# A change to a kernel

A Trainium2 kernel in raw Bass. Each change is traced through the code before it is run; then its result is given, and at the end why.

## The inputs

From the reference program:

~~~python
D_MODEL = 2048
BATCH = 1
SEQ = 256
DEPTH = 1
DEC_BATCH = 8
DEC_SEQ = 8
PAST_LEN = 1024
PAGE_SIZE = 128
HEAD_DIM = 64
A_HEADS = 16
A_PATTERNS = ((128, 1), (512, 4), (2048, 16))
A_WIN = max(w for w, _ in A_PATTERNS)
B_HEADS = 16
B_KV_HEADS = 2
B_GROUP = B_HEADS // B_KV_HEADS
B_WIN = 128
A_WIDTH = A_HEADS * HEAD_DIM
B_WIDTH = B_HEADS * HEAD_DIM
B_KV_WIDTH = B_KV_HEADS * HEAD_DIM
MIX_WIDTH = A_WIDTH + B_WIDTH
IN_WIDTH = 3 * A_WIDTH + B_WIDTH + 2 * B_KV_WIDTH
ATTN_SCALE = HEAD_DIM ** -0.5
N_BUCKETS = 32
MAX_EXACT = N_BUCKETS // 2
MAX_DISTANCE = A_WIN
MEM_LEN = 256
MEM_HEADS = 4
MEM_HEAD_DIM = 128
MEM_WIDTH = MEM_HEADS * MEM_HEAD_DIM
PEER_HEADS = 8
PEER_NKEYS = 128
PEER_EXPERTS = PEER_NKEYS * PEER_NKEYS
PEER_DKEY = 256
PEER_TOPK = 16
TOKEN_BLOCK = 128
BLK = 128
EPS = 1e-6
kernel_name = "hybrid_dilated_swa_peer_decoder_step"
~~~

The reference program's inputs, by name, type and shape:

~~~text
x_prompt: float32 [1, 256, 2048]
x_sample: float32 [8, 8, 2048]
cache_a_k: float32 [1, 8, 1024, 16, 64]
cache_a_v: float32 [1, 8, 1024, 16, 64]
cache_b_k: float32 [1, 8, 128, 2, 64]
cache_b_v: float32 [1, 8, 128, 2, 64]
cache_mem_k: float32 [1, 8, 256, 4, 128]
cache_mem_v: float32 [1, 8, 256, 4, 128]
mem_prompt: float32 [1, 256, 2048]
ln_mix: float32 [1, 2048]
w_in: float32 [1, 2048, 4352]
ln_a_out: float32 [1, 1024]
ln_b_out: float32 [1, 1024]
w_out: float32 [1, 2048, 2048]
b_sinks: float32 [1, 16]
rel_bias: float32 [32, 32]
ln_cross: float32 [1, 2048]
ln_mem: float32 [1, 2048]
w_cq: float32 [1, 2048, 512]
w_ckv: float32 [1, 2048, 1024]
w_co: float32 [1, 512, 2048]
ln_ffn: float32 [1, 2048]
w_pq: float32 [1, 2048, 2048]
sub_keys_1: float32 [1, 128, 128]
sub_keys_2: float32 [1, 128, 128]
expert_u: float32 [1, 16384, 2048]
expert_v: float32 [1, 16384, 2048]
ln_final: float32 [2048]
~~~

## The kernel

This version passes the check below. Parts that the changes do not touch are left out, as marked.

~~~python
import math
from contextlib import ExitStack
import numpy as np
import concourse.bass as bass
from concourse import mybir
F32 = mybir.dt.float32
U32 = mybir.dt.uint32
ALU = mybir.AluOpType
ACT = mybir.ActivationFunctionType
AX_X = mybir.AxisListType.X
P = 128
D = 2048
KT = D // P
NP_TOK, NS_TOK = 256, 64
NT = NP_TOK + NS_TOK
REQ, QPR = 8, 8
HEADS, DH = 16, 64
SCALE = DH ** -0.5
PAST = 1024
MEM, MEM_HEADS, MEM_DH = 256, 4, 128
MEM_SCALE = MEM_DH ** -0.5
EPS = 1e-6
NEG = -1e30
T_QA, T_KA, T_QB, T_KB, T_VA, T_VB, T_IN = 0, 8, 16, 24, 25, 33, 34
VW = 9 * P
USED = 768
FIRST = 256
NEWK = NS_TOK
SW = NEWK + USED
WIN = 15 * QPR
C_MEM, C_IN, C_OUT, C_CQ, C_CO, C_PQ, C_END = 0, 8, 42, 58, 62, 66, 82
WR_N = 4
PH, PK, NKEY = 8, 16, 128
SLOTS = PH * PK
W_IN, W_OUT, W_CQ, W_CO, W_PQ, W_END = 8, 42, 58, 62, 78, 94
RING = 4
def build(nc, d):
    with ExitStack() as ctx:
        def sem(name):
            return ctx.enter_context(nc.semaphore(name))
        def region(name, words):
            return ctx.enter_context(nc.sbuf_tensor(name, [P, words], F32))
        CST = region("CST", 776)
        XT = region("XT", KT * NT)
        WR = region("WR", WR_N * D)
        HT = region("HT", KT * NT)
        QK = region("QK", T_IN * NT)
        VO = region("VO", 3 * VW + KT * NT)
        KV = region("KV", 8 * SW + 6 * 1024)
        VB = region("VB", REQ * P)
        cst_at = [0]
        def const(n):
            cst_at[0] += n
            return CST[:, cst_at[0] - n:cst_at[0]]
        ident, ones = const(P), const(P)
        gains = const(5 * KT)
        G_MIX, G_MEM, G_CROSS, G_FFN, G_AB = (gains[:, i * KT:(i + 1) * KT] for i in range(5))
        sink_prompt, sink_sample = const(HEADS), const(1)
        iota16 = const(PK)
        pair_sel = const(64)
        sub_keys = const(2 * NKEY)
        n_host_const = cst_at[0]
        eps = const(1)
        stat = const(80)
# ... lines 65 to 67 left out
        VT = VO[:, 0:3 * VW].rearrange("p (t w) -> p t w", t=3)
        OT = VO[:, 3 * VW:3 * VW + KT * NT]
# ... lines 70 to 80 left out
        VTF = QK[:, T_VA * NT:T_IN * NT]
# ... lines 82 to 107 left out
        qp = QK[:, 0:KT * 384].rearrange("p (f t) -> p f t", f=KT)
# ... lines 109 to 117 left out
        exp_f = tk[:, 1536:1792]
        eidx_f = tk[:, 1792:1920]
        gexp = [g.rearrange("p (h k) -> p h k", h=PH) for g in (tk[:, 1920:2048], VB[:, 768:896], VB[:, 896:1024])]
        eidx = tk[:, 2048:2432].bitcast(U32).rearrange("p (t s) -> p t s", t=3)
        gate = VB[:, 0:384].rearrange("p (t s) -> p t s", t=3)
        dots = VB[:, 384:768].rearrange("p (t s) -> p t s", t=3)
        pair_gate, pair_idx = tk[:, 2432:2496], tk[:, 2496:2560].bitcast(U32)
        h_tok = [VO[:, t * D:(t + 1) * D] for t in range(3)]
        g_row = VO[:, 3 * D:4 * D]
        u_ring = [KV[:, r * D:(r + 1) * D] for r in range(RING)]
        v_ring = [WR[:, r * D:(r + 1) * D] for r in range(RING)]
        diag = [HT[:, r * P:(r + 1) * P] for r in range(RING)]
        bank = [ctx.enter_context(nc.psum_tensor(f"bank{i}", [P, 512], F32))[:, :] for i in range(4)]
        big = ctx.enter_context(nc.psum_tensor("big", [P, 2048], F32))[:, :]
        bank += [big[:, i * 512:(i + 1) * 512] for i in range(4)]
        s_const, s_memx, s_x, s_tab = sem("consts_in"), sem("mem_in"), sem("x_in"), sem("tables_in")
        s_mask, s_kb, s_vb = sem("mask_in"), sem("kb_in"), sem("vb_in")
        s_w = [sem(f"chunk_in{i}") for i in range(WR_N)]
        s_used = sem("chunk_used")
        s_eps = sem("eps_set")
        s_sq, s_sqadd, s_ss = sem("squares"), sem("squares_added"), sem("square_sums")
        s_rms, s_rs, s_h = sem("rms"), sem("inv_rms"), sem("normed")
        s_ev = sem("evacuated")
        s_memout, s_memev = sem("mem_out"), sem("mem_kept")
        s_bias, s_biasev = sem("bias_ready"), sem("bias_kept")
        s_vt, s_vtev = sem("values_turned"), sem("values_kept")
        s_qz, s_qapart, s_padz = sem("q_zero"), sem("q_apart"), sem("rows_zero")
# ... lines 145 to 153 left out
        s_sP, s_sPev = sem("s_pair_turned"), sem("s_kept")
        s_km = [sem("mem_cache_in0"), sem("mem_cache_in1")]
        s_cS, s_cmax, s_cexp, s_cnrm = sem("c_scores"), sem("c_max"), sem("c_exp"), sem("c_normed")
        s_cT, s_cTev, s_cO, s_cOev = sem("c_turned"), sem("c_turned_kept"), sem("c_out"), sem("c_kept")
        s_cpad = sem("c_pads")
        s_xt, s_xsq, s_xrms, s_ht = sem("x_turned"), sem("x_sq"), sem("x_rms"), sem("h_tok")
        s_grow, s_dup = sem("gain_row_in"), sem("h_dup")
        s_sc, s_scev = sem("k_scores"), sem("k_scores_kept")
        s_dv, s_gx, s_gxe, s_idx = sem("dve_chain"), sem("gate_diff"), sem("gate_exp"), sem("experts_chosen")
        s_ug = [sem(f"u_in{r}") for r in range(RING)]
        s_vg = [sem(f"v_in{r}") for r in range(RING)]
        s_udot, s_gelu, s_coef, s_dg, s_vmm = sem("u_dots"), sem("gelu"), sem("coefs"), sem("diags"), sem("v_added")
        s_res = sem("residual_in_acc")
        s_fsq, s_frms, s_y = sem("y_sq"), sem("y_rms"), sem("y_ready")
        s_ac = sem("act_chain")
        s_attout = sem("attention_outputs")
        s_copy, s_out = sem("cache_copied"), sem("outputs")
        def chunk_wait(eng, c):
            eng.wait_ge(s_w[c % WR_N], 16 * (c // WR_N + 1))
        block = ctx.enter_context(nc.Block())
        N_NORM = {"mem": 0, "mix": 1, "group": 2, "cross": 3, "ffn": 4}
        N_SUM = {"mem": 0, "mix": 1, "group": 2, "cross": 4, "ffn": 5}
        @block.sync
        def _(sp):
            sp.dma_start(mem_x, d["memT"]).then_inc(s_memx, 16)
            sp.dma_start(CST[:, 0:n_host_const], d["consts"]).then_inc(s_const, 16)
            for c in range(WR_N):
                sp.dma_start(WR[:, c * D:(c + 1) * D], d["wall"][c]).then_inc(s_w[c], 16)
            sp.dma_start(XT[:, :], d["xT"]).then_inc(s_x, 16)
            sp.dma_start(tab[:, 0:n_tab], d["tables"]).then_inc(s_tab, 16)
            for c in range(WR_N, C_IN):
                sp.wait_ge(s_used, c - WR_N + 1)
                sp.dma_start(WR[:, (c % WR_N) * D:(c % WR_N + 1) * D], d["wall"][c]).then_inc(s_w[c % WR_N], 16)
            with sp.Fori(0, 8) as i:
                for r in range(WR_N):
                    sp.wait_ge(s_used, i * WR_N + (C_IN + r - WR_N + 1))
                    sp.dma_start(WR[:, r * D:(r + 1) * D], d["wall"][bass.ds(i * WR_N + (C_IN + r), 1)].rearrange("o p w -> (o p) w")).then_inc(s_w[r], 16)
                    for name in ("ka", "va"):
                        src = d[name + "_flat"][bass.ds(i * WR_N + r, 1)].rearrange("o p w -> (o p) w")
                        dst = d[name + "_out"][bass.ds(i * WR_N + r, 1)].rearrange("o p w -> (o p) w")
                        sp.dma_start(dst, src).then_inc(s_copy, 16)
            for c in (C_OUT - 2, C_OUT - 1):
                sp.wait_ge(s_used, c - WR_N + 1)
                sp.dma_start(WR[:, (c % WR_N) * D:(c % WR_N + 1) * D], d["wall"][c]).then_inc(s_w[c % WR_N], 16)
            sp.wait_ge(s_ev, T_IN)
            sp.dma_start(d["kaT_new"], QK[:, T_KA * NT:T_QB * NT]).then_inc(s_attout, 16)
            sp.dma_start(d["kbT_new"], QK[:, T_KB * NT:T_VA * NT]).then_inc(s_attout, 16)
            sp.wait_ge(s_vtev, 9)
            sp.dma_start(d["v_new"], VO[:, 0:2 * VW]).then_inc(s_attout, 16)
            sp.dma_start(d["v_new_s"], VO[0:NS_TOK, 2 * VW:3 * VW]).then_inc(s_attout, 16)
            sp.wait_ge(s_kb, 16)
            sp.dma_start(d["kb_out"], HT[:, 4080:5104]).then_inc(s_attout, 16)
            sp.wait_ge(s_vb, 16)
            sp.dma_start(d["vb_out"], VB[:, :]).then_inc(s_attout, 16)
            sp.wait_ge(s_max, HEADS)
            with sp.Fori(0, (C_PQ - C_OUT) // WR_N) as i:
                for r in range(WR_N):
                    slot = (C_OUT + r) % WR_N
                    sp.wait_ge(s_used, i * WR_N + (C_OUT + r - WR_N + 1))
                    sp.dma_start(WR[:, slot * D:(slot + 1) * D], d["wall"][bass.ds(i * WR_N + (C_OUT + r), 1)].rearrange("o p w -> (o p) w")).then_inc(s_w[slot], 16)
            for c in range(C_PQ, C_PQ + WR_N):
                sp.wait_ge(s_used, W_CO + 4 * (c - C_PQ + 1))
                sp.dma_start(WR[:, (c % WR_N) * D:(c % WR_N + 1) * D], d["wall"][c]).then_inc(s_w[c % WR_N], 16)
            with sp.Fori(0, (C_END - C_PQ) // WR_N - 1) as i:
                for r in range(WR_N):
                    slot = (C_PQ + r) % WR_N
                    sp.wait_ge(s_used, i * WR_N + (W_PQ + r + 1))
                    sp.dma_start(WR[:, slot * D:(slot + 1) * D], d["wall"][bass.ds(i * WR_N + (C_PQ + WR_N + r), 1)].rearrange("o p w -> (o p) w")).then_inc(s_w[slot], 16)
            sp.wait_ge(s_cOev, 10)
            sp.wait_ge(s_h, 16 * 5)
            sp.dma_start(g_row, d["ffn_row"].partition_broadcast(P)).then_inc(s_grow, 16)
            sp.wait_ge(s_ht, 3)
            sp.dma_start(h_tok[2][64:128, :], h_tok[2][0:64, :]).then_inc(s_dup, 16)
            sp.dma_start(g_row, d["fin_row"].partition_broadcast(P)).then_inc(s_grow, 16)
            for t in range(3):
                sp.wait_ge(s_y, t + 1)
                n = P if t < 2 else NS_TOK
                sp.dma_start(d["y"][t * P:t * P + n, :], h_tok[t][0:n, :]).then_inc(s_out, 16)
            sp.wait_ge(s_copy, 2 * 32 * 16)
            sp.wait_ge(s_attout, 6 * 16)
            sp.wait_ge(s_memout, 2 * 16)
            sp.wait_ge(s_out, 3 * 16)
        @block.gpsimd
        def _(pool):
            nc.gpsimd.memset(eps, EPS).then_inc(s_eps, 1)
            pool.dma_start(VB[:, :], d["vb"]).then_inc(s_vb, 16)
            pool.wait_ge(s_memout, 32)
            for k in range(6):
                pool.dma_start(vr[k], d["va"][0, FIRST + k * P:FIRST + (k + 1) * P, :]).then_inc(s_vr[k], 16)
            for j in range(8):
                pool.dma_start(kr[j][:, NEWK:SW], d["kaT"][0, j, :, FIRST:PAST]).then_inc(s_kr[j], 16)
            pool.wait_ge(s_used, W_OUT)
            pool.dma_start(kbT, d["kbT"].rearrange("p (n u) -> p n u", n=REQ)).then_inc(s_kb, 16)
            pool.dma_start(head_mask, d["head_mask"]).then_inc(s_mask, 16)
            for b in (qpad_a[0], qpad_a[1], qpad_b[0], qpad_b[1]):
                nc.gpsimd.memset(b, 0.0).then_inc(s_zero, 1)
            for n in range(1, REQ):
                for j in range(8):
                    pool.wait_ge(s_krused, 8 * (n - 1) + j + 1)
                    pool.dma_start(kr[j][:, NEWK:SW], d["kaT"][n, j, :, FIRST:PAST]).then_inc(s_kr[j], 16)
                for k in range(6):
                    pool.wait_ge(s_vrused, 6 * (n - 1) + k + 1)
                    pool.dma_start(vr[k], d["va"][n, FIRST + k * P:FIRST + (k + 1) * P, :]).then_inc(s_vr[k], 16)
            pool.wait_ge(s_vrused, 6 * REQ)
            for g in range(2):
                if g == 1:
                    pool.wait_ge(s_sPev, 4 * REQ)
                    pool.wait_ge(s_attout, 6 * 16)
                pool.dma_start(km[g].rearrange("p (n w) -> p n w", n=4), d["kmT"][4 * g:4 * g + 4].rearrange("n p w -> p n w")).then_inc(s_km[g], 16)
                pool.dma_start(vm[g].rearrange("p (n w) -> p n w", n=4), d["vm"][4 * g:4 * g + 4].rearrange("n p w -> p n w")).then_inc(s_km[g], 16)
                if g == 0:
                    pool.dma_start(km_p, d["mk_out"]).then_inc(s_km[g], 16)
                    pool.dma_start(vm_p, d["mv_out"]).then_inc(s_km[g], 16)
            def rows(ring, sems, table, idx, n):
                nc.gpsimd.indirect_dma_start(ring[n % RING], None, table, bass.IndirectOffsetOnAxis(idx, 0)).then_inc(sems[n % RING], 16)
            def column(n):
                return eidx[:, n // SLOTS, n % SLOTS:n % SLOTS + 1] if n < 2 * SLOTS else pair_idx[:, n - 2 * SLOTS:n - 2 * SLOTS + 1]
            def u_rows(n):
                pool.wait_ge(s_idx, min(n // SLOTS, 2) + 1)
                if n >= RING:
                    pool.wait_ge(s_udot, n - RING + 1)
                rows(u_ring, s_ug, d["expert_u"], column(n), n)
            def v_rows(n):
                if n >= RING:
                    pool.wait_ge(s_vmm, n + 1)
                rows(v_ring, s_vg, d["expert_v"], column(n), n)
            pool.wait_ge(s_cOev, 10)
            for n in range(SLOTS):
                u_rows(n)
            pool.wait_ge(s_used, W_END)
            nu, nv, n_all = SLOTS, 0, 2 * SLOTS + SLOTS // 2
            lead = 28
            while nv < n_all:
                v_rows(nv)
                nv += 1
                if nv > lead and nu < n_all:
                    u_rows(nu)
                    nu += 1
                if nv == SLOTS:
                    while nu < 2 * SLOTS:
                        u_rows(nu)
                        nu += 1
        @block.scalar
        def _(act):
            nac = [0]
            def link(ins):
                nac[0] += 1
                ins.then_inc(s_ac, 1)
                act.wait_ge(s_ac, nac[0])
            def squares(which, x, width):
                u = N_NORM[which]
                for k in range(KT):
                    if u or k >= 4:
                        act.wait_ge(s_sqadd, 16 * u + k - 3)
                    nc.scalar.activation(sq[:, (k % 4) * NT:(k % 4) * NT + width], x[:, k * width:(k + 1) * width], ACT.Square).then_inc(s_sq, 1)
            def squares_of_stream(which, at):
                u = N_NORM[which]
                for k in range(4):
                    act.wait_ge(s_ev, at + k + 1)
                    act.wait_ge(s_sqadd, 16 * u + k - 3)
                    nc.scalar.activation(sq[:, k * NT:(k + 1) * NT], XT[:, k * NT:(k + 1) * NT], ACT.Square).then_inc(s_sq, 1)
                with act.Fori(1, 4) as i:
                    for r in range(4):
                        act.wait_ge(s_ev, i * 4 + (at + r + 1))
                        act.wait_ge(s_sqadd, i * 4 + (16 * u + r - 3))
                        nc.scalar.activation(sq[:, r * NT:(r + 1) * NT], XT[:, bass.ds(i * (4 * NT) + r * NT, NT)], ACT.Square).then_inc(s_sq, 1)
            def roots(which, width, groups=1):
                before = N_SUM[which]
                for g in range(groups):
                    act.wait_ge(s_ss, before + g + 1)
                    if before + g > 0:
                        act.wait_ge(s_rs, before + g)
                    nc.scalar.activation(rms[:, 0:width], bank[2 + g][:, 0:width], ACT.Sqrt, bias=eps, scale=float(groups) / D).then_inc(s_rms, 1)
            act.wait_ge(s_eps, 1)
            act.wait_ge(s_memx, 16)
# ... lines 329 to 349 left out
            def split_q(p):
                if p == 0:
                    act.wait_ge(s_qz, 1)
                else:
                    act.wait_ge(s_S, p)
                for s in range(2):
                    rows = slice(64 * s, 64 * s + 64)
                    q = QK[rows, ((T_QB if p >= 8 else T_QA) + p % 8) * NT:][:, 0:NP_TOK]
                    ins = nc.scalar.activation(q_apart[rows, s, :], q, ACT.Copy)
                ins.then_inc(s_qapart, 1)
# ... lines 360 to 371 left out
            def turned_p(p):
                for s in range(2):
                    act.wait_ge(s_T, 2 * p + s + 1)
                    if p:
                        act.wait_ge(s_O, 2 * p + s - 1)
                    nc.scalar.activation(probsT_p[:, s, :], bank[s][:, 0:384], ACT.Copy).then_inc(s_Tev, 1)
            split_q(0)
            for it in range(HEADS + 1):
# ... lines 380 to 385 left out
            for n in range(REQ):
                b = 16 + 8 * (n % 2)
                act.wait_ge(s_smax, 2 * n + 1)
                nc.scalar.activation(s_a, s_a, ACT.Exp, bias=stat[:, b:b + 1], scale=1.0, accum_out=stat[:, b + 2:b + 3]).then_inc(s_sexp, 1)
                act.wait_ge(s_smax, 2 * n + 2)
                nc.scalar.activation(s_b, s_b, ACT.Exp, bias=stat[:, b + 1:b + 2], scale=1.0, accum_out=stat[:, b + 3:b + 4])
                nc.scalar.activation(stat[:, b + 4:b + 5], stat[:, b + 1:b + 2], ACT.Exp, bias=sink_sample, scale=1.0).then_inc(s_sexp, 1)
                act.wait_ge(s_sT, 3 * n + 1)
                nc.scalar.activation(pT_a[0:NEWK, 0:P], bank[2][0:NEWK, 0:P], ACT.Copy)
                nc.scalar.activation(pT_a[:, P:384], bank[2][:, P:384], ACT.Copy).then_inc(s_sTev, 1)
                act.wait_ge(s_sT, 3 * n + 2)
                nc.scalar.activation(pT_a[:, 384:896], bank[3][:, 0:512], ACT.Copy).then_inc(s_sTev, 1)
                act.wait_ge(s_sT, 3 * n + 3)
                nc.scalar.activation(pT_b[:, 0:P], bank[7][:, 256:384], ACT.Copy)
                nc.scalar.activation(pT_b[0:NEWK, P:2 * P], bank[7][0:NEWK, 384:512], ACT.Copy).then_inc(s_sTev, 1)
            act.wait_ge(s_attout, 6 * 16)
            act.wait_ge(s_sPev, 4 * REQ)
# ... lines 403 to 406 left out
            def exp_c(u):
                act.wait_ge(s_cmax, u + 1)
                if u >= 2:
                    act.wait_ge(s_cT, u - 1)
                nb = u % 2
                nc.scalar.activation(probs_c[:, nb, :], bank[3 + nb][:, 0:256], ACT.Exp, bias=stat[:, 64 + nb:65 + nb], scale=MEM_SCALE, accum_out=stat[:, 66 + nb:67 + nb]).then_inc(s_cexp, 1)
            def turned_c(u):
                act.wait_ge(s_cT, u + 1)
                if u >= 2:
                    act.wait_ge(s_cO, u - 1)
                nc.scalar.activation(probsT_c[:, u % 2, :], bank[5][:, 0:256], ACT.Copy).then_inc(s_cTev, 1)
            for it in range(11):
                if it < 10:
                    exp_c(it)
                if it >= 1:
                    turned_c(it - 1)
            squares_of_stream("ffn", T_IN + KT + 4)
            roots("ffn", NT)
            for t in range(3):
                m = P if t < 2 else NS_TOK
                act.wait_ge(s_xt, t + 1)
                if t == 0:
                    act.wait_ge(s_h, 80)
                link(nc.scalar.activation(h_tok[t][0:m, :], big[0:m, :], ACT.Square, accum_out=stat[0:m, 30 + t:31 + t]))
                nc.scalar.activation(stat[0:m, 33 + t:34 + t], stat[0:m, 30 + t:31 + t], ACT.Sqrt, bias=eps[0:m, :], scale=1.0 / D).then_inc(s_xrms, 1)
            def gate_exp(t):
                act.wait_ge(s_gx, t + 1)
                nc.scalar.activation(gexp[t], gexp[t], ACT.Exp).then_inc(s_gxe, 1)
            def gelu(t):
                n = SLOTS if t < 2 else SLOTS // 2
                act.wait_ge(s_udot, min((t + 1) * SLOTS, 2 * SLOTS + SLOTS // 2))
                nc.scalar.activation(dots[:, t, 0:n], dots[:, t, 0:n], ACT.Gelu).then_inc(s_gelu, 1)
            def diagonals(t):
                n = SLOTS if t < 2 else SLOTS // 2
                src, w = (ident, P) if t < 2 else (pair_sel, 64)
                act.wait_ge(s_coef, t + 1)
                with act.Fori(0, n // RING) as i:
                    for r in range(RING):
                        act.wait_ge(s_vmm, i * RING + (t * SLOTS + r + 1))
                        nc.scalar.activation(diag[r][:, 0:w], src, ACT.Copy, scale=dots[:, t, bass.ds(i * RING + r, 1)]).then_inc(s_dg, 1)
            def finish(t):
                m = P if t < 2 else NS_TOK
                act.wait_ge(s_vmm, min((t + 1) * SLOTS, 2 * SLOTS + SLOTS // 2) + RING)
                link(nc.scalar.activation(h_tok[t][0:m, :], big[0:m, :], ACT.Square, accum_out=stat[0:m, 40 + t:41 + t]))
                nc.scalar.activation(stat[0:m, 43 + t:44 + t], stat[0:m, 40 + t:41 + t], ACT.Sqrt, bias=eps[0:m, :], scale=1.0 / D).then_inc(s_frms, 1)
            for t in range(3):
                gate_exp(t)
                if t:
                    finish(t - 1)
                gelu(t)
                diagonals(t)
            finish(2)
        @block.vector
        def _(dve):
            ndv = [0]
            def link(ins):
                ndv[0] += 1
                ins.then_inc(s_dv, 1)
                dve.wait_ge(s_dv, ndv[0])
            def add_square(u, k, width, per=KT):
                a, q = acc[k // per], sq[:, (k % 4) * NT:(k % 4) * NT + width]
                dve.wait_ge(s_sq, 16 * u + k + 1)
                if k % per == 0:
                    nc.vector.tensor_copy(a[:, 0:width], q).then_inc(s_sqadd, 1)
                else:
                    dve.wait_ge(s_sqadd, 16 * u + k)
                    nc.vector.tensor_tensor(a[:, 0:width], a[:, 0:width], q, ALU.add).then_inc(s_sqadd, 1)
            def norm(which, x, gain, out, width, groups=1, added=False):
                base = N_SUM[which]
                u = N_NORM[which]
                if not added:
                    for k in range(KT):
                        add_square(u, k, width, KT // groups)
                per = KT // groups
                for g in range(groups):
                    dve.wait_ge(s_rms, base + g + 1)
                    nc.vector.reciprocal(rs[:, 0:width], rms[:, 0:width]).then_inc(s_rs, 1)
                    dve.wait_ge(s_rs, base + g + 1)
                    for k in range(g * per, (g + 1) * per):
                        nc.vector.scalar_tensor_tensor(out=out[:, k * width:(k + 1) * width], in0=x[:, k * width:(k + 1) * width],
                                                       scalar=gain[:, k:k + 1], in1=rs[:, 0:width], op0=ALU.mult, op1=ALU.mult).then_inc(s_h, 1)
                    dve.wait_ge(s_h, 16 * u + (g + 1) * per)
            dve.wait_ge(s_const, 16)
            norm("mem", mem_x, G_MEM, mem_x, MEM)
            norm("mix", XT, G_MIX, HT, NT)
            dve.wait_ge(s_used, W_IN)
            with dve.Fori(0, 8) as i:
                for r in range(4):
                    dve.wait_ge(s_used, i * 4 + (W_IN + r + 1))
                    nc.vector.tensor_scalar(QK[:, bass.ds(i * (4 * NT) + r * NT, NT)], bank[r % 2][:, 0:NT], 1.0, None, ALU.mult).then_inc(s_ev, 1)
            for f in (T_IN - 2, T_IN - 1):
                dve.wait_ge(s_used, W_IN + f + 1)
                nc.vector.tensor_scalar(QK[:, f * NT:(f + 1) * NT], bank[f % 2][:, 0:NT], 1.0, None, ALU.mult).then_inc(s_ev, 1)
            dve.wait_ge(s_ev, T_IN)
            for n in range(16):
                dve.wait_ge(s_bias, n + 1)
# ... lines 503 to 517 left out
            def mark(ins):
                ndv[0] += 1
                ins.then_inc(s_dv, 1)
                return ndv[0]
            def by_block(a):
                return a.rearrange("p (s q) -> p s q", s=2)
# ... lines 524 to 565 left out
            def out_p(p):
                for s in range(2):
                    dve.wait_ge(s_O, 2 * p + s + 1)
                    nc.vector.tensor_copy(OT[64 * s:64 * s + 64, p * NT:p * NT + NP_TOK], bank[2 + s][0:64, 0:256]).then_inc(s_Oev, 1)
# ... lines 570 to 624 left out
            def keep_s(n):
                dve.wait_ge(s_sP, n + 1)
                t0 = NP_TOK + QPR * n
                for m in range(2):
                    for s in range(2):
                        dst = OT[64 * s:64 * s + 64, m * 8 * NT:(m + 1) * 8 * NT].rearrange("p (j t) -> p j t", t=NT)[:, :, t0:t0 + QPR]
                        src = bank[7][64 * m:64 * m + 64, 128 + 64 * s:192 + 64 * s].rearrange("p (j q) -> p j q", q=QPR)
                        nc.vector.tensor_copy(dst, src).then_inc(s_sPev, 1)
# ... lines 633 to 672 left out
            def pads_c(g):
                if g:
                    dve.wait_ge(s_cS, 9)
                for h in range(4):
                    dst = qpad_c.rearrange("p (n h c) -> p n h c", n=4, h=4)[:, :, h, 0:QPR]
                    src = qc[:, h, NP_TOK + 32 * g:NP_TOK + 32 * g + 32].rearrange("p (n q) -> p n q", q=QPR)
                    nc.vector.tensor_copy(dst, src).then_inc(s_cpad, 1)
            def max_c(u):
                nb = u % 2
                dve.wait_ge(s_cS, u + 1)
                if u:
                    dve.wait_ge(s_cmax, u)
                link(nc.vector.tensor_reduce(stat[:, 56:57], bank[3 + nb][:, 0:256], AX_X, ALU.max))
                nc.vector.tensor_scalar(stat[:, 64 + nb:65 + nb], stat[:, 56:57], -MEM_SCALE, None, ALU.mult).then_inc(s_cmax, 1)
            def norm_c(u):
                nb = u % 2
                dve.wait_ge(s_cexp, u + 1)
                link(nc.vector.reciprocal(stat[:, 68 + nb:69 + nb], stat[:, 66 + nb:67 + nb]))
                nc.vector.tensor_scalar(probs_c[:, nb, :], probs_c[:, nb, :], stat[:, 68 + nb:69 + nb], None, ALU.mult).then_inc(s_cnrm, 1)
            def out_c(u):
                dve.wait_ge(s_cO, u + 1)
# ... lines 694 to 707 left out
                if 1 <= it <= 10:
                    norm_c(it - 1)
                if it >= 2:
                    out_c(it - 2)
                if it == 8:
                    pads_c(1)
            add_to_stream(T_IN + KT + 4, N_NORM["ffn"])
            norm("ffn", XT, G_FFN, HT, NT, added=True)
            for f in range(KT):
                dve.wait_ge(s_used, W_PQ + f + 1)
                nc.vector.tensor_copy(qp[:, f, 0:NT], bank[f % 2][:, 0:NT])
                nc.vector.tensor_copy(qp[:, f, NT:384], bank[f % 2][:, NP_TOK:NT]).then_inc(s_ev, 1)
            dve.wait_ge(s_grow, 16)
            for t in range(3):
                m = P if t < 2 else NS_TOK
                dve.wait_ge(s_xrms, t + 1)
                link(nc.vector.reciprocal(stat[0:m, 36 + t:37 + t], stat[0:m, 33 + t:34 + t]))
                nc.vector.scalar_tensor_tensor(out=h_tok[t][0:m, :], in0=big[0:m, :], scalar=stat[0:m, 36 + t:37 + t], in1=g_row[0:m, :], op0=ALU.mult, op1=ALU.mult).then_inc(s_ht, 1)
            def top_k(src, values, indices, n):
                for half in range(2):
                    o = slice(8 * half, 8 * half + 8)
                    for x in range(n):
                        ins = nc.vector.max(values(x)[:, o], src(x))
                    link(ins)
                    for x in range(n):
                        ins = nc.vector.max_index(indices(x)[:, o], values(x)[:, o], src(x))
                    link(ins)
                    if half == 0:
                        for x in range(n):
                            ins = nc.vector.match_replace(src(x), values(x)[:, o], src(x), -3e38)
                        link(ins)
            def choose(t):
                dve.wait_ge(s_sc, t + 1)
                for q in range(4):
                    ins = nc.vector.tensor_copy(sc[:, q * 512:(q + 1) * 512], bank[q])
                ins.then_inc(s_scev, 1)
                dve.wait_ge(s_scev, t + 1)
                top_k(lambda x: sc[:, x * P:(x + 1) * P], lambda x: top_v[:, x // 2, x % 2, :], lambda x: top_i[:, x // 2, x % 2, :], 2 * PH)
                nc.vector.tensor_copy(top_f, top_i)
                cand = sc.rearrange("p (h i j) -> p h i j", h=PH, i=PK)
                link(nc.vector.tensor_tensor(cand, top_v[:, :, 0, :].unsqueeze(3).broadcast_to([P, PH, PK, PK]), top_v[:, :, 1, :].unsqueeze(2).broadcast_to([P, PH, PK, PK]), ALU.add))
                top_k(lambda h: sc[:, h * 256:(h + 1) * 256], lambda h: best[:, h, :], lambda h: pos[:, h, :], PH)
                nc.vector.tensor_scalar(pos_i[:, 0:SLOTS], pos.rearrange("p h k -> p (h k)"), 4, None, ALU.logical_shift_right)
                link(nc.vector.tensor_scalar(pos_i[:, SLOTS:2 * SLOTS], pos.rearrange("p h k -> p (h k)"), 15, None, ALU.bitwise_and))
                link(nc.vector.tensor_copy(pos_f, pos_i))
                nc.vector.tensor_tensor(gexp[t], best, best[:, :, 0:1].broadcast_to([P, PH, PK]), ALU.subtract).then_inc(s_gx, 1)
                oh = sc.rearrange("p (s i) -> p s i", i=PK)
                oh4 = sc.rearrange("p (h k i) -> p h k i", h=PH, k=PK)
                for z in range(2):
                    link(nc.vector.tensor_tensor(oh, pos_f[:, z * SLOTS:(z + 1) * SLOTS].unsqueeze(2).broadcast_to([P, SLOTS, PK]), iota16.unsqueeze(1).broadcast_to([P, SLOTS, PK]), ALU.is_equal))
                    link(nc.vector.tensor_tensor(oh4, oh4, top_f[:, :, z, :].unsqueeze(2).broadcast_to([P, PH, PK, PK]), ALU.mult))
                    link(nc.vector.tensor_reduce(exp_f[:, z * SLOTS:(z + 1) * SLOTS], oh, AX_X, ALU.add))
                link(nc.vector.scalar_tensor_tensor(out=eidx_f, in0=exp_f[:, 0:SLOTS], scalar=float(NKEY), in1=exp_f[:, SLOTS:2 * SLOTS], op0=ALU.mult, op1=ALU.add))
                if t < 2:
                    nc.vector.tensor_copy(eidx[:, t, :], eidx_f).then_inc(s_idx, 1)
                else:
                    link(nc.vector.tensor_copy(eidx[:, t, :], eidx_f))
                    for s in range(2):
                        rows = slice(64 * s, 64 * s + 64)
                        ins = nc.vector.tensor_copy(pair_idx[rows, :], eidx[rows, 2, 64 * s:64 * s + 64])
                    ins.then_inc(s_idx, 1)
            def weigh(t):
                dve.wait_ge(s_gxe, t + 1)
                link(nc.vector.tensor_reduce(stat[:, 60:68], gexp[t], AX_X, ALU.add))
                link(nc.vector.reciprocal(stat[:, 68:76], stat[:, 60:68]))
                link(nc.vector.tensor_tensor(gate[:, t, :].rearrange("p (h k) -> p h k", h=PH), gexp[t], stat[:, 68:76].unsqueeze(2).broadcast_to([P, PH, PK]), ALU.mult))
                if t == 2:
                    for s in range(2):
                        rows = slice(64 * s, 64 * s + 64)
                        link(nc.vector.tensor_copy(pair_gate[rows, :], gate[rows, 2, 64 * s:64 * s + 64]))
            def u_dots(t):
                n = SLOTS if t < 2 else SLOTS // 2
                if t == 2:
                    dve.wait_ge(s_dup, 16)
                with dve.Fori(0, n // RING) as i:
                    for r in range(RING):
                        dve.wait_ge(s_ug[r], i * 16 + 16 * (t * SLOTS // RING + 1))
                        nc.vector.scalar_tensor_tensor(out=u_ring[r], in0=u_ring[r], scalar=1.0, in1=h_tok[t], op0=ALU.mult, op1=ALU.mult,
                                                       accum_out=dots[:, t, bass.ds(i * RING + r, 1)]).then_inc(s_udot, 1)
            def coefs(t):
                n = SLOTS if t < 2 else SLOTS // 2
                dve.wait_ge(s_gelu, t + 1)
                g = gate[:, t, :] if t < 2 else pair_gate
                nc.vector.tensor_tensor(dots[:, t, 0:n], dots[:, t, 0:n], g, ALU.mult).then_inc(s_coef, 1)
            def finish(t):
                m = P if t < 2 else NS_TOK
                dve.wait_ge(s_frms, t + 1)
                link(nc.vector.reciprocal(stat[0:m, 46 + t:47 + t], stat[0:m, 43 + t:44 + t]))
                nc.vector.scalar_tensor_tensor(out=h_tok[t][0:m, :], in0=big[0:m, :], scalar=stat[0:m, 46 + t:47 + t], in1=g_row[0:m, :], op0=ALU.mult, op1=ALU.mult).then_inc(s_y, 1)
            dve.wait_ge(s_ht, 3)
            choose(0)
            weigh(0)
            u_dots(0)
            coefs(0)
            choose(1)
            choose(2)
            u_dots(1)
            weigh(1)
            dve.wait_ge(s_grow, 32)
            finish(0)
            coefs(1)
            u_dots(2)
            weigh(2)
            finish(1)
            coefs(2)
            finish(2)
        @block.tensor
        def _(pe):
            def mm(out, lhsT, rhs, start=True, stop=True):
                return nc.tensor.matmul(out, lhsT, rhs, start=start, stop=stop, skip_group_check=True)
            def norm(which, width, groups=1):
                before = N_SUM[which]
                for g in range(groups):
                    if before and g == 0:
                        pe.wait_ge(s_rms, before)
                    pe.wait_ge(s_sqadd, 16 * N_NORM[which] + (g + 1) * KT // groups)
                    mm(bank[2 + g][:, 0:width], ones, acc[g][:, 0:width]).then_inc(s_ss, 1)
            pe.wait_ge(s_const, 16)
            norm("mem", MEM)
# ... lines 827 to 846 left out
            def project(slot, x, b, normed=None):
                for k in range(KT):
                    if normed is not None:
                        pe.wait_ge(s_h, normed + k + 1)
                    ins = mm(bank[b][:, 0:NT], WR[:, slot * D + k * P:slot * D + (k + 1) * P], x[:, k * NT:(k + 1) * NT], start=(k == 0), stop=(k == KT - 1))
                return ins
            def tile(slot, x, b, arrived, free, normed=None):
                pe.wait_ge(s_w[slot], arrived)
                if free is not None:
                    pe.wait_ge(s_ev, free)
                project(slot, x, b, normed).then_inc(s_used, 1)
            pe.wait_ge(s_memev, 4)
# ... lines 859 to 903 left out
            def turn_p(p):
                for s in range(2):
                    pe.wait_ge(s_nrm, 2 * p + s + 1)
                    if p:
                        pe.wait_ge(s_Tev, 2 * p + s - 1)
                    for b in range(3):
                        ins = nc.tensor.transpose(bank[s][:, b * P:(b + 1) * P], probs_p[:, p % 2, s, b * P:(b + 1) * P], ident)
                    ins.then_inc(s_T, 1)
# ... lines 912 to 973 left out
            def pair_s(n):
                pe.wait_ge(s_sOev, n + 1)
                if n:
                    pe.wait_ge(s_sPev, 4 * n)
                nc.tensor.transpose(bank[7][:, 128:256], o_pair, ident).then_inc(s_sP, 1)
# ... lines 979 to 988 left out
            def stream_tiles(x, at, c_at, normed):
                for r in range(4):
                    tile((c_at + r) % 4, x, r % 2, 16 * ((c_at + r) // 4 + 1), at + r - 1, None if r else normed)
                with pe.Fori(1, 4) as i:
                    for r in range(4):
                        tile((c_at + r) % 4, x, r % 2, i * 16 + 16 * ((c_at + r) // 4 + 1), i * 4 + (at + r - 1))
# ... lines 995 to 1019 left out
            def turn_c(u):
                pe.wait_ge(s_cnrm, u + 1)
                if u:
                    pe.wait_ge(s_cTev, u)
                for b in range(2):
                    ins = nc.tensor.transpose(bank[5][:, b * P:(b + 1) * P], probs_c[:, u % 2, b * P:(b + 1) * P], ident)
                ins.then_inc(s_cT, 1)
# ... lines 1027 to 1050 left out
            for f in range(KT):
                c = C_CO + f // 4
                chunk_wait(pe, c)
                if f >= 2:
                    pe.wait_ge(s_ev, at + f - 1)
                for k in range(4):
                    w = WR[:, (c % 4) * D + (f % 4) * 512 + k * P:][:, 0:P]
                    ins = mm(bank[f % 2][:, 0:NT], w, oc[:, k, :], start=(k == 0), stop=(k == 3))
                ins.then_inc(s_used, 1)
            at += KT
            norm("ffn", NT)
            stream_tiles(HT, at, C_PQ, 64)
            at += KT
            for t in range(3):
                m = P if t < 2 else NS_TOK
                if t:
                    pe.wait_ge(s_ht, t)
                for k in range(KT):
                    ins = nc.tensor.transpose(big[0:m, k * P:(k + 1) * P], XT[:, k * NT + t * P:k * NT + t * P + m], ident)
                ins.then_inc(s_xt, 1)
            pe.wait_ge(s_ev, at)
            for t in range(3):
                if t:
                    pe.wait_ge(s_scev, t)
                for x in range(2 * PH):
                    ins = mm(bank[x // 4][:, (x % 4) * P:(x % 4 + 1) * P], qp[:, x, t * P:(t + 1) * P], sub_keys[:, (x % 2) * NKEY:(x % 2 + 1) * NKEY])
                ins.then_inc(s_sc, 1)
            pe.sem_inc(s_vmm, RING)
            for t in range(3):
                m = P if t < 2 else NS_TOK
                n = SLOTS if t < 2 else SLOTS // 2
                pe.wait_ge(*((s_y, t) if t else (s_ht, 3)))
                for k in range(KT):
                    mm(big[0:m, k * P:(k + 1) * P], XT[:, k * NT + t * P:k * NT + t * P + m], ident, start=(k % 4 == 0), stop=False)
                with pe.Fori(0, n // RING) as i:
                    for r in range(RING):
                        pe.wait_ge(s_vg[r], i * 16 + 16 * (t * SLOTS // RING + 1))
                        pe.wait_ge(s_dg, i * RING + (t * SLOTS + r + 1))
                        for q in range(4):
                            ins = mm(big[0:m, q * 512:(q + 1) * 512], diag[r][:, 0:m], v_ring[r][:, q * 512:(q + 1) * 512], start=False, stop=False)
                        ins.then_inc(s_vmm, 1)
def bucket(dist):
    dist = np.maximum(np.asarray(dist), 0)
    ratio = np.log(np.maximum(dist, 1) / 16) / math.log(2048 / 16)
    large = np.minimum(16 + (ratio * 16).astype(np.int32), 31)
    return np.where(dist < 16, dist, large).astype(np.int32)
def one_hot(dist, mixer, masked=None):
    dist = np.asarray(dist)
    out = np.zeros((32,) + dist.shape, np.float32)
    b = bucket(dist)
    assert b.max() < 30
    np.put_along_axis(out, b[None], 1.0, axis=0)
    held_a = (dist <= 128).astype(int) + ((dist % 4 == 0) & (dist <= 512)) + (dist % 16 == 0)
# ... lines 1104 to 1110 left out
def kernel(**inputs):
# ... lines 1112 to 1115 left out
    def tiles(a):
        return a.T.reshape(-1, P, a.shape[0]).transpose(1, 0, 2).reshape(P, -1)
    pair = np.arange(1024).reshape(2, 8, 64).transpose(1, 0, 2).ravel()
    at = np.arange(512).reshape(32, 2, 8)
    key_order = np.concatenate([at[:, 1].ravel(), at[:, 0].ravel(), np.arange(512, PAST)])
    def chunks(w):
        return w.reshape(-1, P, w.shape[1] // P, P).transpose(2, 1, 0, 3).reshape(w.shape[1] // P, P, -1)
# ... lines 1123 to 1134 left out
    def gain(g):
        return g.reshape(KT, P).T
# ... lines 1137 to 1140 left out
        np.eye(P, dtype=f32), np.ones((P, P), f32), *gains, np.broadcast_to(sinks, (P, HEADS)),
# ... lines 1142 to 1186 left out
    d = {k: nc.dram_tensor(k, v.shape, mybir.dt.from_np(v.dtype), kind="ExternalInput").ap() for k, v in arrays.items()}
    d |= {k: nc.dram_tensor(k, s, F32, kind="ExternalOutput").ap() for k, s in outs.items()}
# ... lines 1189 to 1203 left out
    def sampled(old, new, drop):
        return np.concatenate([old[:, drop:], new[NP_TOK:].reshape(REQ, QPR, *new.shape[1:])], axis=1)[None]
# ... lines 1206 to 1213 left out
~~~

## The check

Each version is built for the chip and then run in the instruction-level simulator with its race detector on. The run must end, and the outputs must be finite and agree with the reference within bounds. A version can fail by a data race, a semaphore race, a deadlock, NaN or inf, wrong values, a read of memory that it has not written, or a refusal by the build. The simulator fills memory that was never written with NaN and refuses most reads of bytes that still belong to an earlier tile.

## Change 1, to the kernel above

~~~diff
--- before.py
+++ after.py
@@ -34,6 +34,12 @@
 SLOTS = PH * PK
 W_IN, W_OUT, W_CQ, W_CO, W_PQ, W_END = 8, 42, 58, 62, 78, 94
 RING = 4
+ROWS = (SLOTS, SLOTS, SLOTS // 2)
+SHARED_FROM = (SLOTS, SLOTS // 2, 0)
+def on_vector(t, s):
+    return s >= SHARED_FROM[t] and s % RING == RING - 1
+def rows_added(t, s, vector):
+    return sum(on_vector(u, v) == vector for u in range(t + 1) for v in range(ROWS[u] if u < t else s))
 def build(nc, d):
     with ExitStack() as ctx:
         def sem(name):
@@ -127,9 +133,10 @@
         u_ring = [KV[:, r * D:(r + 1) * D] for r in range(RING)]
         v_ring = [WR[:, r * D:(r + 1) * D] for r in range(RING)]
         diag = [HT[:, r * P:(r + 1) * P] for r in range(RING)]
-        bank = [ctx.enter_context(nc.psum_tensor(f"bank{i}", [P, 512], F32))[:, :] for i in range(4)]
+        low = ctx.enter_context(nc.psum_tensor("low", [P, 2048], F32))[:, :]
         big = ctx.enter_context(nc.psum_tensor("big", [P, 2048], F32))[:, :]
-        bank += [big[:, i * 512:(i + 1) * 512] for i in range(4)]
+        bank = [half[:, i * 512:(i + 1) * 512] for half in (low, big) for i in range(4)]
+        y_acc = [big, low, big]
         s_const, s_memx, s_x, s_tab = sem("consts_in"), sem("mem_in"), sem("x_in"), sem("tables_in")
         s_mask, s_kb, s_vb = sem("mask_in"), sem("kb_in"), sem("vb_in")
         s_w = [sem(f"chunk_in{i}") for i in range(WR_N)]
@@ -163,7 +170,7 @@
         s_ug = [sem(f"u_in{r}") for r in range(RING)]
         s_vg = [sem(f"v_in{r}") for r in range(RING)]
         s_udot, s_gelu, s_coef, s_dg, s_vmm = sem("u_dots"), sem("gelu"), sem("coefs"), sem("diags"), sem("v_added")
-        s_res = sem("residual_in_acc")
+        s_vsum, s_vall = sem("v_summed"), sem("tile_complete")
         s_fsq, s_frms, s_y = sem("y_sq"), sem("y_rms"), sem("y_ready")
         s_ac = sem("act_chain")
         s_attout = sem("attention_outputs")
@@ -275,7 +282,11 @@
                 rows(u_ring, s_ug, d["expert_u"], column(n), n)
             def v_rows(n):
                 if n >= RING:
-                    pool.wait_ge(s_vmm, n + 1)
+                    t, s = (n - RING) // SLOTS, (n - RING) % SLOTS
+                    if on_vector(t, s):
+                        pool.wait_ge(s_vsum, rows_added(t, s, True) + 1)
+                    else:
+                        pool.wait_ge(s_vmm, RING + rows_added(t, s, False) + 1)
                 rows(v_ring, s_vg, d["expert_v"], column(n), n)
             pool.wait_ge(s_cOev, 10)
             for n in range(SLOTS):
@@ -422,6 +433,9 @@
                     turned_c(it - 1)
             squares_of_stream("ffn", T_IN + KT + 4)
             roots("ffn", NT)
+            def gate_exp(t):
+                act.wait_ge(s_gx, t + 1)
+                nc.scalar.activation(gexp[t], gexp[t], ACT.Exp).then_inc(s_gxe, 1)
             for t in range(3):
                 m = P if t < 2 else NS_TOK
                 act.wait_ge(s_xt, t + 1)
@@ -429,32 +443,40 @@
                     act.wait_ge(s_h, 80)
                 link(nc.scalar.activation(h_tok[t][0:m, :], big[0:m, :], ACT.Square, accum_out=stat[0:m, 30 + t:31 + t]))
                 nc.scalar.activation(stat[0:m, 33 + t:34 + t], stat[0:m, 30 + t:31 + t], ACT.Sqrt, bias=eps[0:m, :], scale=1.0 / D).then_inc(s_xrms, 1)
-            def gate_exp(t):
-                act.wait_ge(s_gx, t + 1)
-                nc.scalar.activation(gexp[t], gexp[t], ACT.Exp).then_inc(s_gxe, 1)
             def gelu(t):
                 n = SLOTS if t < 2 else SLOTS // 2
                 act.wait_ge(s_udot, min((t + 1) * SLOTS, 2 * SLOTS + SLOTS // 2))
                 nc.scalar.activation(dots[:, t, 0:n], dots[:, t, 0:n], ACT.Gelu).then_inc(s_gelu, 1)
             def diagonals(t):
-                n = SLOTS if t < 2 else SLOTS // 2
                 src, w = (ident, P) if t < 2 else (pair_sel, 64)
                 act.wait_ge(s_coef, t + 1)
-                with act.Fori(0, n // RING) as i:
-                    for r in range(RING):
-                        act.wait_ge(s_vmm, i * RING + (t * SLOTS + r + 1))
-                        nc.scalar.activation(diag[r][:, 0:w], src, ACT.Copy, scale=dots[:, t, bass.ds(i * RING + r, 1)]).then_inc(s_dg, 1)
+                for lo, hi, per in ((0, SHARED_FROM[t], RING), (SHARED_FROM[t], ROWS[t], RING - 1)):
+                    if lo == hi:
+                        continue
+                    at = rows_added(t, lo, False)
+                    with act.Fori(0, (hi - lo) // RING) as i:
+                        for r in range(per):
+                            act.wait_ge(s_vmm, i * per + (RING + at + r + 1 - per))
+                            nc.scalar.activation(diag[r][:, 0:w], src, ACT.Copy, scale=dots[:, t, bass.ds(i * RING + (lo + r), 1)]).then_inc(s_dg, 1)
             def finish(t):
                 m = P if t < 2 else NS_TOK
-                act.wait_ge(s_vmm, min((t + 1) * SLOTS, 2 * SLOTS + SLOTS // 2) + RING)
-                link(nc.scalar.activation(h_tok[t][0:m, :], big[0:m, :], ACT.Square, accum_out=stat[0:m, 40 + t:41 + t]))
+                if t:
+                    act.wait_ge(s_vall, t)
+                else:
+                    act.wait_ge(s_vmm, RING + SLOTS)
+                link(nc.scalar.activation(h_tok[t][0:m, :], y_acc[t][0:m, :], ACT.Square, accum_out=stat[0:m, 40 + t:41 + t]))
                 nc.scalar.activation(stat[0:m, 43 + t:44 + t], stat[0:m, 40 + t:41 + t], ACT.Sqrt, bias=eps[0:m, :], scale=1.0 / D).then_inc(s_frms, 1)
-            for t in range(3):
-                gate_exp(t)
-                if t:
-                    finish(t - 1)
-                gelu(t)
-                diagonals(t)
+            gate_exp(0)
+            gelu(0)
+            diagonals(0)
+            gate_exp(1)
+            gelu(1)
+            finish(0)
+            diagonals(1)
+            gate_exp(2)
+            gelu(2)
+            finish(1)
+            diagonals(2)
             finish(2)
         @block.vector
         def _(dve):
@@ -717,12 +739,13 @@
                 dve.wait_ge(s_used, W_PQ + f + 1)
                 nc.vector.tensor_copy(qp[:, f, 0:NT], bank[f % 2][:, 0:NT])
                 nc.vector.tensor_copy(qp[:, f, NT:384], bank[f % 2][:, NP_TOK:NT]).then_inc(s_ev, 1)
-            dve.wait_ge(s_grow, 16)
-            for t in range(3):
-                m = P if t < 2 else NS_TOK
-                dve.wait_ge(s_xrms, t + 1)
-                link(nc.vector.reciprocal(stat[0:m, 36 + t:37 + t], stat[0:m, 33 + t:34 + t]))
-                nc.vector.scalar_tensor_tensor(out=h_tok[t][0:m, :], in0=big[0:m, :], scalar=stat[0:m, 36 + t:37 + t], in1=g_row[0:m, :], op0=ALU.mult, op1=ALU.mult).then_inc(s_ht, 1)
+            def token_major():
+                dve.wait_ge(s_grow, 16)
+                for t in range(3):
+                    m = P if t < 2 else NS_TOK
+                    dve.wait_ge(s_xrms, t + 1)
+                    link(nc.vector.reciprocal(stat[0:m, 36 + t:37 + t], stat[0:m, 33 + t:34 + t]))
+                    nc.vector.scalar_tensor_tensor(out=h_tok[t][0:m, :], in0=big[0:m, :], scalar=stat[0:m, 36 + t:37 + t], in1=g_row[0:m, :], op0=ALU.mult, op1=ALU.mult).then_inc(s_ht, 1)
             def top_k(src, values, indices, n):
                 for half in range(2):
                     o = slice(8 * half, 8 * half + 8)
@@ -789,14 +812,26 @@
                 dve.wait_ge(s_gelu, t + 1)
                 g = gate[:, t, :] if t < 2 else pair_gate
                 nc.vector.tensor_tensor(dots[:, t, 0:n], dots[:, t, 0:n], g, ALU.mult).then_inc(s_coef, 1)
+            def v_share(t):
+                for s in range(SHARED_FROM[t] + RING - 1, ROWS[t], RING):
+                    n = rows_added(t, s, True)
+                    dve.wait_ge(s_vg[RING - 1], 16 * ((t * SLOTS + s) // RING + 1))
+                    if s < SHARED_FROM[t] + RING:
+                        if t == 1:
+                            dve.wait_ge(s_coef, 2)
+                        nc.vector.tensor_scalar(h_tok[t], v_ring[RING - 1], dots[:, t, s:s + 1], None, ALU.mult).then_inc(s_vsum, 1)
+                    else:
+                        dve.wait_ge(s_vsum, n)
+                        nc.vector.scalar_tensor_tensor(out=h_tok[t], in0=v_ring[RING - 1], scalar=dots[:, t, s:s + 1], in1=h_tok[t], op0=ALU.mult, op1=ALU.add).then_inc(s_vsum, 1)
             def finish(t):
                 m = P if t < 2 else NS_TOK
                 dve.wait_ge(s_frms, t + 1)
                 link(nc.vector.reciprocal(stat[0:m, 46 + t:47 + t], stat[0:m, 43 + t:44 + t]))
-                nc.vector.scalar_tensor_tensor(out=h_tok[t][0:m, :], in0=big[0:m, :], scalar=stat[0:m, 46 + t:47 + t], in1=g_row[0:m, :], op0=ALU.mult, op1=ALU.mult).then_inc(s_y, 1)
+                nc.vector.scalar_tensor_tensor(out=h_tok[t][0:m, :], in0=y_acc[t][0:m, :], scalar=stat[0:m, 46 + t:47 + t], in1=g_row[0:m, :], op0=ALU.mult, op1=ALU.mult).then_inc(s_y, 1)
+            choose(0)
+            token_major()
+            weigh(0)
             dve.wait_ge(s_ht, 3)
-            choose(0)
-            weigh(0)
             u_dots(0)
             coefs(0)
             choose(1)
@@ -804,12 +839,15 @@
             u_dots(1)
             weigh(1)
             dve.wait_ge(s_grow, 32)
+            coefs(1)
             finish(0)
-            coefs(1)
             u_dots(2)
             weigh(2)
+            coefs(2)
+            v_share(1)
             finish(1)
-            coefs(2)
+            dve.wait_ge(s_coef, 3)
+            v_share(2)
             finish(2)
         @block.tensor
         def _(pe):
@@ -1061,6 +1099,14 @@
             norm("ffn", NT)
             stream_tiles(HT, at, C_PQ, 64)
             at += KT
+            def scores(t):
+                if t:
+                    pe.wait_ge(s_scev, t)
+                for x in range(2 * PH):
+                    ins = mm(bank[x // 4][:, (x % 4) * P:(x % 4 + 1) * P], qp[:, x, t * P:(t + 1) * P], sub_keys[:, (x % 2) * NKEY:(x % 2 + 1) * NKEY])
+                ins.then_inc(s_sc, 1)
+            pe.wait_ge(s_ev, at)
+            scores(0)
             for t in range(3):
                 m = P if t < 2 else NS_TOK
                 if t:
@@ -1068,27 +1114,36 @@
                 for k in range(KT):
                     ins = nc.tensor.transpose(big[0:m, k * P:(k + 1) * P], XT[:, k * NT + t * P:k * NT + t * P + m], ident)
                 ins.then_inc(s_xt, 1)
-            pe.wait_ge(s_ev, at)
-            for t in range(3):
-                if t:
-                    pe.wait_ge(s_scev, t)
-                for x in range(2 * PH):
-                    ins = mm(bank[x // 4][:, (x % 4) * P:(x % 4 + 1) * P], qp[:, x, t * P:(t + 1) * P], sub_keys[:, (x % 2) * NKEY:(x % 2 + 1) * NKEY])
-                ins.then_inc(s_sc, 1)
+            scores(1)
+            scores(2)
             pe.sem_inc(s_vmm, RING)
             for t in range(3):
                 m = P if t < 2 else NS_TOK
-                n = SLOTS if t < 2 else SLOTS // 2
-                pe.wait_ge(*((s_y, t) if t else (s_ht, 3)))
+                if t == 0:
+                    pe.wait_ge(s_ht, 3)
+                elif t == 1:
+                    pe.wait_ge(s_scev, 3)
+                else:
+                    pe.wait_ge(s_y, 1)
+                acc_t = y_acc[t][0:m, :]
                 for k in range(KT):
-                    mm(big[0:m, k * P:(k + 1) * P], XT[:, k * NT + t * P:k * NT + t * P + m], ident, start=(k % 4 == 0), stop=False)
-                with pe.Fori(0, n // RING) as i:
-                    for r in range(RING):
-                        pe.wait_ge(s_vg[r], i * 16 + 16 * (t * SLOTS // RING + 1))
-                        pe.wait_ge(s_dg, i * RING + (t * SLOTS + r + 1))
-                        for q in range(4):
-                            ins = mm(big[0:m, q * 512:(q + 1) * 512], diag[r][:, 0:m], v_ring[r][:, q * 512:(q + 1) * 512], start=False, stop=False)
-                        ins.then_inc(s_vmm, 1)
+                    ins = mm(acc_t[:, k * P:(k + 1) * P], XT[:, k * NT + t * P:k * NT + t * P + m], ident, start=(k % 4 == 0), stop=False)
+                for lo, hi, per in ((0, SHARED_FROM[t], RING), (SHARED_FROM[t], ROWS[t], RING - 1)):
+                    if lo == hi:
+                        continue
+                    at = rows_added(t, lo, False)
+                    with pe.Fori(0, (hi - lo) // RING) as i:
+                        for r in range(per):
+                            pe.wait_ge(s_vg[r], i * 16 + 16 * ((t * SLOTS + lo) // RING + 1))
+                            pe.wait_ge(s_dg, i * per + (at + r + 1))
+                            for q in range(4):
+                                ins = mm(acc_t[:, q * 512:(q + 1) * 512], diag[r][:, 0:m], v_ring[r][:, q * 512:(q + 1) * 512], start=False, stop=False)
+                            ins.then_inc(s_vmm, 1)
+                if t:
+                    pe.wait_ge(s_vsum, rows_added(t, ROWS[t], True))
+                    for q in range(4):
+                        ins = mm(acc_t[:, q * 512:(q + 1) * 512], (ident if t < 2 else pair_sel), h_tok[t][:, q * 512:(q + 1) * 512], start=False, stop=True)
+                    ins.then_inc(s_vall, 1)
 def bucket(dist):
     dist = np.maximum(np.asarray(dist), 0)
     ratio = np.log(np.maximum(dist, 1) / 16) / math.log(2048 / 16)
~~~

### Trace

**1. Hunks.**
- Constants: ROWS=(128,128,64), SHARED_FROM=(128,64,0), and helpers `on_vector` and `rows_added`.
- PSUM: four bank tensors become `low`; `bank` is cut from `low` and `big`; `y_acc=[big, low, big]`.
- Semaphores: `s_res` goes; `s_vsum` and `s_vall` come.
- Pool `v_rows`: the release of slot n%4 comes from `s_vmm` or `s_vsum`.
- Scalar: `gate_exp` is moved, `diagonals` is split in two loops, `finish` waits on `s_vall`, and the final order is rewritten.
- Vector: `token_major` becomes a function placed after `choose(0)`. `v_share` is new and writes `h_tok[1]` and `h_tok[2]`. The final order is rewritten.
- Tensor: `scores(0)` comes before the transposes, and tile 1 accumulates in `low`. Slot 3 is skipped in the shared parts, and a last matmul adds `h_tok[t]`.

**2. PSUM.** `low` and `big` are each 2048 fp32, four banks of 2 KiB, eight banks in all, so the space is unchanged. Each `q*512` slice is one bank. Tile 1 starts writing `low` after `pe.wait_ge(s_scev, 3)`. That increment hangs on the last of `choose(2)`'s four copies out of `bank[0..3]`, and VectorE is strict FIFO, so all readers are past. Tile 2 takes `big` after `s_y` 1, when both ScalarE's Square and the vector `finish(0)` have read it. No bank conflict there.

**3. Scores first.** Can `scores(0)` overwrite live banks? `pe.wait_ge(s_ev, at)` stands before it, so banks 0 and 1 are evacuated. Bank 2 held the ffn sum, whose reader gave `s_rms` before the normed tiles could run. The transposes write `big` only. PE's wait `s_ht` 1 for the second transpose needs `token_major`, which follows `choose(0)`, and that needs only `s_sc` 1, already given. `gate_exp(0)` on ScalarE follows its three Squares, so `weigh(0)` gets `s_gxe` 1. No cycle. The placement of `sc` and `top_*` is in left-out lines, so whether `choose(0)` overlaps something the skipped `s_ht` wait protected is not visible.

**4. Counts.** PE rows: 128 for tile 0, 64 + 48 for tile 1 (total 240), 48 for tile 2. Vector rows: tile 1 s=67,71..127 (16), tile 2 s=3..63 (16).
- PE second loop of tile 1: `at`=192, s_vg wait 16*((128+64)//4+1)=16*49, s_dg 193 for the first row. Row 192 is the 49th on slot 0. Right.
- Last trip i=15, r=2: s_dg 192+45+3=240. Right.
- Tile 2: `at`=240, s_vg 16*65. Right.
- Diagonal reuse, per=3: the wait is `3i + (4+at+r+1-3)`. For i=0, r=0 it is 194, that is 190 real matmul rows. `diag[0]` was last used by PE row index 188, so 189 suffices. It is safe.
- Pool n=195: n-4 is (1,63), not a vector row, so s_vmm >= 4+191+1=196. Right. n=199: n-4 is (1,67), a vector row, so `s_vsum >= 1`. n=256: (1,124), s_vmm >= 4+237+1=242, which is that row's own index 237 done. Right.

**5. Does Pool deliver tile 2's u rows before it can block on `s_vsum`?** The loop begins with nu=128. The first paired u comes at nv=29; at nv=128, nu is 228 and then runs to 256. From nv=129 to nv=192, u rows 256 to 319 are issued. So every u row is out before `v_rows(192)`. `u_dots(2)` can therefore complete with no vector share done, and this order closes that question.

**6. Tile 0 and early tile 1.** Vector `coefs(0)` gives `s_coef` 1. ScalarE runs `diagonals(0)`, PE consumes rows 0..127, and `gate_exp(1)` and `gelu(1)` follow with `u_dots(1)` done. `coefs(1)` gives `s_coef` 2. ScalarE's `finish(0)` waits `s_vmm` 132, reachable. Vector `finish(0)` gives `s_y` 1. ScalarE enters `diagonals(1)`. Rows 128..191 all belong to PE and flow with Pool's interleaved u rows, so `u_dots(2)` ends.

**7. The shared part of tile 1: who moves?** Vector order is
`u_dots(2)`, `weigh(2)`, `coefs(2)`, `v_share(1)`.
`weigh(2)` begins with `dve.wait_ge(s_gxe, t + 1)`, which is 3. The third `s_gxe` is raised in `gate_exp(2)`. ScalarE's order is
`finish(0)`, `diagonals(1)`, `gate_exp(2)`, `gelu(2)`.
So vector needs ScalarE to leave `diagonals(1)` before the first `s_vsum`. Can it leave? By hand:
- Pool issues `v_rows(192)` to `v_rows(198)`; 195 lands in slot 3 for vector. Then `v_rows(199)` waits `s_vsum >= 1`. Nobody else increments `s_vsum`, and Pool issues rows in order, so row 200 and later never start.
- PE, loop two: i=0 uses 192,193,194; i=1 uses 196,197,198, leaving 198 real rows, s_vmm = 202. At i=2, r=0 it waits `s_vg[0]` >= 32+16*49=816, the 51st row of slot 0, which is row 200. It stops.
- ScalarE, second loop: i=2, r=2 waits 6+4+192+2+1-3=202, met. i=3, r=0 waits 9+194=203. s_vmm is 202. It stops.
- Vector waits `s_gxe` 3, and has 2.

The cycle is vector `weigh(2)` → ScalarE `diagonals(1)` → PE row 200 → Pool `v_rows(199)` → vector `v_share(1)`.

**8. Is there slack that breaks it?** The ring holds four rows and `RING` credits are already counted in the 202. Even if `weigh(2)` passed, `coefs(2)` waits `s_gelu` 3, also behind `diagonals(1)`. All these programs are in order per engine, so no timing avoids the stop. Had the vector taken its share before `weigh(2)`, the wait would be met, but the printed order places it after.

**9. The rest.** `v_share(1)` overwriting `h_tok[1]` follows `coefs(1)`, which waits `s_gelu` 2 and thus `s_udot` 256, so its readers are done. The final matmul waits for `rows_added(t, ROWS[t], True)`, 16 then 32, and `s_vall` protects ScalarE's Square into `h_tok[t]`. For tile 2, `pair_sel` [128,64] against 128 partitions of `h_tok[2]` folds the pairs as the scaled diagonals did. `tensor_scalar` and `scalar_tensor_tensor` read SBUF with a [P,1] scalar, legal on VectorE. None of this tail is reached.

**10. Weighing.** Nothing printed shows a race or bad operand before the stop. The unseen placement of `sc` is a mere possibility, while the four-engine cycle of step 7 is met on every schedule. The forecast is that the run hangs in the shared half of tile 1, with Pool on `s_vsum` 1, ScalarE on `s_vmm` 203, PE on `s_vg[0]` 816 and Vector on `s_gxe` 3.

Verdict before the run: it deadlocks (chance of passing: 2 in 100).

### Result

The version deadlocked.

~~~text
DeadlockException: Deadlock detected!
simulate(): machine quiescent with 10 timeline(s) still parked — deadlock:
  Core 0: DVE waits for ACT, ACT waits for PE, PE waits for PL, PL waits for DVE.
  The program has branches, so an instruction said to be still to come may never run.
  Core 0: DVE is stuck at I-6347 (TensorReduce, kernel.py:794): gate_exp (Sem187) is 2 and must be >= 3. ACT I-4245 (Activation, kernel.py:438) would add 1, but comes 11 instructions after I-9021, where ACT is stuck.
  Core 0: ACT is stuck at I-9021 (FusedRegOps, just before kernel.py:460): v_added (Sem201) is 202 and must be >= 203. PE I-8882 (Matmult, kernel.py:855) adds 1 on each pass of its loop, and PE is stuck in that loop at I-9069; 5 more instructions would add to it.
  Core 0: PE is stuck at I-9069 (FusedRegOps, just before kernel.py:855): v_in0 (Sem193) is 800 and must be >= 816. PL I-2908 (DMACopy, kernel.py:275) would add 16, but comes 3 instructions after I-2903, where PL is stuck; 29 more instructions would add to it.
  Core 0: PL is stuck at I-2903 (RegisterMove, just before kernel.py:275): v_summed (Sem202) is 0 and must be >= 1. DVE I-6361 (TensorScalarPtr, kernel.py:822) would
~~~

## Trying a fix

Step 7 names this cycle: DVE at gate_exp 2 of 3, ACT at v_added 202 of 203, PE at v_in0 800 of 816, PL at v_summed 0 of 1, whose line is cut. `v_share(1)` must precede `weigh(2)`; `gelu(2)` cannot precede `diagonals(1)`.

~~~diff
--- before.py
+++ after.py
@@ -843,7 +843,7 @@
             finish(0)
             u_dots(2)
+            v_share(1)
             weigh(2)
             coefs(2)
-            v_share(1)
             finish(1)
             dve.wait_ge(s_coef, 3)
~~~

`v_share(1)` needs only `s_coef` 2 and rows in slot 3, so `s_vsum` rises to 16 and Pool, PE and `diagonals(1)` finish tile 1. Then `s_gxe` 3, `s_gelu` 3 and `s_vall` 1 can come. `h_tok[1]` has no reader left after `coefs(1)`, and no count changes. Tile 2 takes its share after `coefs(2)`, while `diagonals(2)` waits only on met events. The risk is a race in the tail not yet run, or in a left-out buffer placement. Chance of passing: 86 in 100.

The patched version passed the check.

The patched version passed in the simulator, and it was not run on a chip. The reorder cures the cycle and removes no wait; it gives up `weigh(2)` and `coefs(2)` ahead of the share. Two "only" claims in the forecast are false: `v_share(1)` also has `dve.wait_ge(s_vsum, n)`, met by its own earlier rows, and `diagonals(2)` waits on `s_vmm`, which PE still raises during tile 2. Its "must precede" holds only for the printed ScalarE order: `gate_exp(2)` waits on `s_gx` 3 alone, so ahead of `diagonals(1)` it would let `weigh(2)` pass before the share.

## Why change 1 failed

The rule is program order on each engine: a release must not stand behind a wait that needs that release. Before the change, Pool's reuse of every `v_ring` slot waited on `s_vmm` alone, raised by PE, so no vector instruction after `u_dots(2)` stood between two rows of tile 1.

A chip would hang too: the waits cannot be met in the printed program orders, and the Trainium skill's page on debugging hangs names an unsatisfiable set of semaphore waits as a cause.

The trace in hindsight. The forecast of the trace was right, and step 7 decided it. Step 8 rightly saw that `coefs(2)` would block even with `weigh(2)` freed; the patch puts `v_share(1)` before both. Step 7's stop does not depend on where `sc` and `top_*` lie, which step 3 left open because those lines are left out. The failing run does not settle that; the patched version keeps the same early `choose(0)` and passed, which removes the doubt for the simulator's check only. The tail in step 9 was not reached in the failing run, but ran in the patched version.

To carry over. When a share of a ring's rows moves to another engine, list each wait that engine meets before each release, and check that none needs an increment that comes only after rows queued behind that release.
